# A change to a kernel

A Trainium2 kernel in raw Bass. Each change is traced through the code before it is run; then its result is given, and at the end why.

## The inputs

From the reference program:

~~~python
D_MODEL = 1024
BATCH = 1
SEQ = 512
DEPTH = 1
GRID_W = 64
CTX_LEN = 256
N_MIXERS = 2
N_CONV_LAYERS = (DEPTH + N_MIXERS - 1) // N_MIXERS
N_DELTA_LAYERS = DEPTH // N_MIXERS
CONV_WIDTH = 31
DN_HEADS = 8
DN_HEAD_DIM = D_MODEL // DN_HEADS
DN_SHORT_CONV = 5
DN_CHUNK = 64
N_DIRS = 2
DN_QKV = 3 * D_MODEL
DN_IN = 4 * D_MODEL + 2 * N_DIRS * DN_HEADS
FFN_HIDDEN = 4 * D_MODEL
EPS = 1e-6
DEPTH_2 = 2
N_DIFF_HEADS = 6
DIFF_HEAD_DIM = 64
DIFF_V_DIM = 2 * DIFF_HEAD_DIM
N_FOURIER_GROUPS = 4
FOURIER_GROUP_DIM = 64
ATTN_QK_W = N_DIFF_HEADS * 2 * DIFF_HEAD_DIM
ATTN_V_W = N_DIFF_HEADS * DIFF_V_DIM
FOURIER_W = N_FOURIER_GROUPS * FOURIER_GROUP_DIM
EVEN_IN_W = 2 * ATTN_QK_W + ATTN_V_W + FOURIER_W
EVEN_MIX_W = ATTN_V_W + FOURIER_W
CONV_K = 3
N_EXPERTS = 16
EC_CAPACITY_FACTOR = 2
D_EXPERT = 1024
ROPE_BASE = 10000.0
Q_BLOCK = 128
N_EVEN = (DEPTH_2 + 1) // 2
N_ODD = DEPTH_2 // 2
_drawn_inputs = setup_inputs
def setup_inputs(seed=0):
    out = dict(first_inputs(seed))
    for name, value in second_inputs(seed + 1).items():
        if name != "x":
            out[name + "_2"] = value
    return out
def setup_inputs(seed=0):
    import zlib
    import numpy as np
    out = dict(_drawn_inputs(seed))
    spreads = {}
    factors = {'norm1_g': 8.0,
     'norm2_g': 4.751,
     'conv_b_pw1': 8.0,
     'conv_b_dw': 6.403,
     'conv_ln_g': 8.0,
     'conv_ln_b': 8.0,
     'conv_b_pw2': 6.919,
     'norm_mix_2': 4.344,
     'norm_ffn_2': 5.709,
     'attn_q_norm_2': 8.0,
     'attn_k_norm_2': 8.0,
     'lam_q2_2': 3.125,
     'lam_k2_2': 2.686,
     'attn_subln_2': 8.0}
    for name, (base, spread) in spreads.items():
        noise = np.random.default_rng([zlib.crc32(name.encode()), seed]).standard_normal(out[name].shape)
        drawn = base * np.exp(spread * noise) if base else spread * noise
        out[name] = __import__('jax').numpy.asarray(drawn.astype(out[name].dtype))
    for name, factor in factors.items():
        out[name] = (out[name] * factor).astype(out[name].dtype)
    return out
~~~

## The kernel

This version passes the check below. Parts that the changes do not touch are left out, as marked.

~~~python
from contextlib import ExitStack
import numpy as np
import concourse.bass as bass
from concourse import mybir
F32 = mybir.dt.float32
ALU = mybir.AluOpType
ACT = mybir.ActivationFunctionType
AX = mybir.AxisListType
P = 128
D = 1024
DT = D // P
N = 512
NT = N // P
# ... lines 14 to 23 left out
QKW = HEADS * 2 * HD
E = 16
CAP = 2 * N // E
PAIRS = E // 2
# ... lines 28 to 47 left out
for _n, _w in (("ident", 128), ("ones_d", 128), ("ones_v", 128), ("ones_h", 128), ("rope", 128), ("dft_d", 256),
# ... lines 49 to 52 left out
def constants():
# ... lines 54 to 57 left out
    put("ident", np.eye(P))
# ... lines 59 to 80 left out
def block_kernel(nc, A, out):
# ... lines 82 to 87 left out
    def tiles(engines):
        t0 = len(tile_by)
        tile_by.extend(engines)
        return t0
    def add(src, release, slot=None):
        n = len(stream)
        stream.append((src, n % RING if slot is None else slot))
# ... lines 95 to 98 left out
    T_X = tiles(["dve"] * 8)
    T_V = tiles(["dve"] * 2)
    B_MOD = {0: add_mod(0)}
    T_PW1 = tiles(["act"] * 16)
# ... lines 103 to 111 left out
    T_PW2 = tiles(["act"] * 8)
    B_PW2 = [add(blk(A["conv_w_pw2"][0], 0, b * N), ("tile_done", T_PW2 + 4 * b + 4)) for b in range(2)]
    T_W1, T_W2, B_W1, B_W2 = {}, {}, {}, {}
    for half in range(2):
        T_W1[half] = tiles(["act"] * 16)
        T_W2[half] = tiles(["dve"] * 8)
# ... lines 118 to 122 left out
        for nh in range(2):
            for kq in range(2):
                B_W2[half].append(add(blk(A["mlp_w2"][0], half * 2048 + kq * D, nh * N),
                                      ("tile_done", T_W2[half] + 4 * nh + 4)))
    T_C = tiles(["dve"] * 8)
    B_IN = []
    units = []
    IN_ORDER = [[("q", i) for i in range(4)],
                [("q", 4), ("q", 5), ("k", 0), ("k", 1), ("c", 0), ("c", 1)],
                [("k", i) for i in range(2, 6)] + [("c", i) for i in range(2, 6)],
                [("v", i) for i in range(NT + CT)],
                [("w", i) for i in range(NT + CT)] + [("f", 0), ("f", 1)]]
    in_tiles = []
    for b, order in enumerate(IN_ORDER):
        for kind, i in order:
            t = tiles(["dve" if kind == "f" else "act"])
            in_tiles.append((b, kind, i, t))
            if kind in "qkc":
                units.append((kind, i, t))
        assert (len(stream) - 58) < 5 and len(stream) >= 58
        B_IN.append(add(blk(A["attn_w_in_2"][0], 0, b * N), ("tile_done", t + 1), 4 + b % 2))
    T_F1 = tiles(["dve"] * 4)
    T_F2 = tiles(["dve"] * 2)
    B_CS = add(blk(A["dft_n"], 0, 0), ("tile_done", T_F2 + 2), 5)
    T_WO = tiles(["dve"] * 8)
    B_WO = [add(blk(A["attn_w_out_2"][0], 0, b * N), ("tile_done", T_WO + 4 * b + 4), 4 + b) for b in range(2)]
    FIRST = len(stream)
# ... lines 150 to 161 stand in the diff
            T_O[j] = tiles(["act", "dve", "dve"])
    for half in range(2):
        last = T_O[4 * half + 3]
        for pos, part in enumerate((1, 2, 0)):
            order_o.append((part, half))
            add(blk(A["conv_w_in_2"][0], 0, part * D + half * N), ("tile_done", last + pos + 1))
    T_OO = tiles(["dve"] * 8)
    for b in range(2):
        add(blk(A["conv_w_out_2"][0], 0, b * N), ("tile_done", T_OO + 4 * b + 4))
    add_route(1)
    T_OUT = tiles(["dve"] * 8)
# ... lines 173 to 179 left out
    for n, (src, slot) in enumerate(stream):
# ... lines 181 to 189 left out
    tile_free = []
    for e in tile_by:
        count[e] += 1
        tile_free.append((e, count[e]))
    with ExitStack() as ctx:
        def sb(name, shape, dt=F32):
            return ctx.enter_context(nc.sbuf_tensor(name, shape, dt))
        S = {}
# ... lines 198 to 200 left out
        psum = ctx.enter_context(nc.psum_tensor("psum", [P, 8, 512], F32))
        STAT, MISC = 6, 7
        ring = sb("ring", [P, RING * BLK])
        xT = sb("xT", [P, DT, N])
        hT = sb("hT", [P, DT, N])
# ... lines 206 to 224 left out
        rw = sb("rw", [P, 2, DT, E])
        small = sb("small", [P, 32])
        logits = sb("logits", [P, NT, E])
        aff = sb("aff", [P, NT, E])
        pos = sb("pos", [P, NT, E])
        top8 = sb("top8", [E, 8])
# ... lines 231 to 233 left out
        ident, cos, sin = const("ident"), const("cos"), const("sin")
# ... lines 235 to 245 left out
        x_tok = hT[:, :, :].rearrange("p a b -> p (a b)").rearrange("p (t d) -> p t d", t=NT)
# ... lines 247 to 255 left out
        vtok = carve(ring, 2 * BLK, NT + CT, QKW)
# ... lines 257 to 261 left out
        dft1 = carve(arena, 4096, NT, 512)
# ... lines 263 to 271 left out
        h_tok = carve(arena, 0, NT, D)
        xsT = carve(arena, 4096, DT, P)
        sel = carve(arena, 5120, NT, 2, CAP)
        gsel = carve(arena, 5632, NT, 2, CAP)
# ... lines 276 to 280 left out
        lgT, affT, left = (carve(arena, 10752 + N * m, N)[0:E, :] for m in range(3))
        out_tok = carve(arena, 0, NT, D)
        landed = [sem(f"landed{i}") for i in range(RING)]
        for name in (
            "vec_in", "x_in", "ctx_in", "const_in", "small_in", "stored",
            "tile_done", "act_free", "dve_free", "act_link", "dve_link", "pool_link", "pads_zero",
            "tap_ready", "tap_added", "c_silu", "mod_row", "mod_row_sb", "mod_turned", "mod_raw_ready", "mod_ready",
            "sq_ready", "sq_used", "rms_ready", "scaled", "h_ready",
            "u_ready", "conv_done", "mean_done", "mean_sb", "centered",
            "x_pw2", "x_moe", "gains", "hid_ready", "lam_sum", "lam_exp", "qk_in",
# ... lines 291 to 293 left out
            "soft_exp", "aff_ready", "pos_ready", "acc_zero",
# ... lines 295 to 299 left out
        FREE = {"act": S["act_free"], "dve": S["dve_free"]}
        def emptied(t0):
            return lambda j: (FREE[tile_free[t0 + j][0]], tile_free[t0 + j][1])
# ... lines 303 to 310 left out
        NORM1, LN, NORM2, FINAL, CTXN, MIX0, FFN0, MIX1, FFN1 = range(9)
        BIASED = {NORM1: 0, LN: 1, NORM2: 2, CTXN: 3, MIX0: 4, FFN0: 5, MIX1: 6, FFN1: 7}
        block = ctx.enter_context(nc.Block())
        @block.sync
        def _(sp):
            def load(n):
                src, slot = stream[n]
# ... lines 318 to 320 left out
                sp.dma_start(slot_ap(slot), src).then_inc(landed[slot], 16)
            def load_experts(layer):
# ... lines 323 to 331 left out
                with sp.Fori(0, PAIRS) as i:
# ... lines 333 to 336 left out
                    for m, (w, half, name, value) in enumerate(plan):
                        sp.wait_ge(S[name], value)
                        for e in range(2):
                            slot = (s0 + 2 * m + e) % RING
                            src = w[bass.ds(2 * i + e, 1), :, :, half * N:(half + 1) * N]
                            sp.dma_start(slot_ap(slot), src.rearrange("e p k n -> p (e k) n"))\
# ... lines 343 to 349 left out
            for n in range(FIRST, SECOND):
                if prev_of[n] is not None and n < FIRST + RING:
                    sp.wait_ge(S["down_done"], 2 * PAIRS + 1)
                    src, slot = stream[n]
                    sp.dma_start(slot_ap(slot), src).then_inc(landed[slot], 16)
# ... lines 355 to 357 left out
            for t in range(NT):
                sp.wait_ge(*emptied(T_OUT)(2 * t + 1))
                sp.dma_start(out[0, t * P:(t + 1) * P, :], out_tok[:, t, :]).then_inc(S["stored"], 16)
            sp.wait_ge(S["stored"], 16 * NT)
        @block.gpsimd
        def _(pool):
# ... lines 364 to 373 left out
            def mod_bias(rnd):
                a, r = divmod(rnd, 3)
# ... lines 376 to 378 left out
                for m, v in enumerate(slots):
# ... lines 380 to 395 left out
            for m, j in enumerate(POOL_CONV):
# ... lines 397 to 406 left out
            mod_bias(2)
            made.append(len(made) + 1)
            pool.tensor_tensor(gain[:, 7, :], modv[:, 0, 16:24], vecT[:, COL["b_pw2"]:COL["b_pw2"] + 8], ALU.mult)\
                .then_inc(S["gains"], 1)
            make_gain(1, 0, 32, ("norm2_g", 0))
            for rnd in range(3, 9):
                mod_bias(rnd)
                if rnd == 5:
                    make_gain(2, 1, 8, ("mix_g", 0))
                    make_gain(3, 2, 8, ("mix_g", 0))
                    make_gain(4, 1, 32, ("ffn_g", 0))
# ... lines 418 to 424 stand in the diff
            S_ = S
            g0 = [("c", 0), ("c_2", 8), ("norm2_g", 32), ("norm1_g", 24), ("conv_b_pw1", 48), ("conv_b_dw", 64),
                  ("conv_ln_g", 72), ("conv_ln_b", 80), ("conv_b_pw2", 88)]
            n_vec = 0
            def rows(dst, src):
                nonlocal n_vec
                act.dma_start(dst, src).then_inc(S_["vec_in"], 16)
                n_vec += 1
            for name, at in g0:
                w = A[name].shape[1] // P
                rows(vec_rows[at:at + w, 0, :], A[name][0].rearrange("(r p) -> r p", p=P))
# ... lines 436 to 442 left out
            for m, name in enumerate(("attn_q_norm_2", "attn_k_norm_2")):
# ... lines 444 to 448 left out
            rows(vec_rows[48:128, 2, :], taps[0:80])
            rows(vec_rows[0:128, 3, :], taps[80:208])
            rows(vec_rows[0:40, 4, :], taps[208:248])
            assert n_vec == N_VEC
            for m, name in enumerate(("lam_q1_2", "lam_k1_2", "lam_q2_2", "lam_k2_2")):
                act.dma_start(lam_in[:, m, :], A[name][0].partition_broadcast(P)).then_inc(S_["small_in"], 16)
            for layer in range(2):
                act.dma_start(rw[:, layer, :, :], A["router_w_2"][layer].rearrange("(k p) e -> p k e", p=P))\
                    .then_inc(S_["small_in"], 16)
            link_n = [0]
            def link(ins):
# ... lines 460 to 467 stand in the diff
                        act.wait_ge(S["sq_used"], g - 1)
                    act.activation(sq[:, g % 2, 0:width], src[:, j, :], ACT.Square).then_inc(S["sq_ready"], 1)
            def root(n, width=N):
                act.wait_ge(S["sq_used"], DT * n + DT)
                if n:
                    act.wait_ge(S["scaled"], DT * n)
                act.activation(rms[:, 0:width], psum[:, STAT, 0:width], ACT.Sqrt, bias=eps[:, 0:1])\
                    .then_inc(S["rms_ready"], 1)
            def shift(n, dst, bias, func=ACT.Identity):
                for j in range(DT):
                    act.wait_ge(S["scaled"], DT * n + j + 1)
                    act.activation(dst[:, j, :], dst[:, j, :], func, bias=bias[:, j:j + 1]).then_inc(S["h_ready"], 1)
            def mod_row(rnd):
                act.wait_ge(S["mod_row"], rnd + 1)
                act.activation(mod_rows[:, :], psum[:, MISC, :], ACT.Copy).then_inc(S["mod_row_sb"], 1)
            def mod_turned(rnd):
# ... lines 484 to 486 left out
                for m, c in enumerate(picks):
                    act.activation(mod_raw[:, rnd, m, :].rearrange("p (q j) -> p q j", q=4), view[:, :, :, c], ACT.Copy)\
# ... lines 489 to 493 left out
            act.wait_ge(FREE["dve"], T_V + 2)
# ... lines 495 to 497 left out
            squares(NORM1, xT, emptied(T_X))
# ... lines 499 to 502 left out
            shift(NORM1, hT, modv[:, 0, 0:8])
            def pw1(j):
                for m, dst in enumerate((glu_s, glu_a)):
                    t = T_PW1 + 2 * j + m
                    act.wait_ge(S["tile_done"], t + 1)
# ... lines 508 to 510 left out
                    act.activation(dst[:, j % 2, :], psum[:, t % 6, :], ACT.Sigmoid if m == 0 else ACT.Identity,
                                   bias=vecT[:, col:col + 1]).then_inc(FREE["act"], 1)
# ... lines 513 to 516 left out
            for m, j in enumerate(POOL_CONV):
                for k in range(TAPS):
# ... lines 519 to 533 left out
                    else:
                        act.activation(dst, u, ACT.Copy, scale=w).then_inc(S["tap_ready"], 1)
            act.wait_ge(S["mean_done"], 1)
            act.activation(tmp[:, 0, :], psum[:, STAT, :], ACT.Copy).then_inc(S["mean_sb"], 1)
            squares(LN, cv, lambda j: (S["centered"], j + 1))
            root(LN)
            shift(LN, hT, vecT[:, COL["ln_b"]:COL["ln_b"] + 8], ACT.Silu)
            act.wait_ge(S["gains"], 2)
            for j in range(DT):
                t = T_PW2 + j
                act.wait_ge(S["tile_done"], t + 1)
                if j >= 2:
# ... lines 546 to 552 stand in the diff
                .then_inc(S["ctx_in"], 16)
            for half in range(2):
                for m in range(16):
                    t = T_W1[half] + m
                    act.wait_ge(S["tile_done"], t + 1)
                    act.activation(hid[:, m, :], psum[:, t % 6, :], ACT.Relu).then_inc(FREE["act"], 1)
                    if m in (3, 7, 11):
                        mod_row(3 + 3 * half + m // 4)
                    if m in (4, 8, 12):
                        mod_turned(3 + 3 * half + m // 4 - 1)
            squares(FINAL, xT, emptied(T_W2[1]))
            root(FINAL)
            squares(CTXN, xcT, emptied(T_C), NC)
            root(CTXN, NC)
            shift(CTXN, hcT, modv[:, 2, 0:8])
            squares(MIX0, xT, lambda j: (S["scaled"], DT * FINAL + j + 1))
            root(MIX0)
            shift(MIX0, hT, modv[:, 1, 0:8])
            act.wait_ge(S["lam_sum"], 2)
            act.activation(lam[:, 2:4], lam[:, 0:2], ACT.Exp).then_inc(S["lam_exp"], 1)
            def unit_in(u):
                kind, i, t = units[u]
                w = NC if kind == "c" else N
                act.wait_ge(S["tile_done"], t + 1)
# ... lines 577 to 580 left out
                act.activation(qs[:, u % 4, 0:w], psum[:, t % 6, 0:w], ACT.Copy).then_inc(S["qk_in"], 1)
                act.activation(sq[:, u % 2, 0:w], psum[:, t % 6, 0:w], ACT.Square).then_inc(FREE["act"], 1)
# ... lines 583 to 589 left out
            for b, kind, i, t in in_tiles:
# ... lines 591 to 595 left out
                elif kind in "vw":
# ... lines 597 to 599 left out
                    act.wait_ge(S["tile_done"], t + 1)
                    if kind == "v":
                        dst, src = vtok[:, i, 0:N], psum[:, t % 6, :]
                    else:
                        dst, src = vtok[:, i, N:QKW], psum[:, t % 6, 0:QKW - N]
                    act.activation(dst, src, ACT.Copy).then_inc(FREE["act"], 1)
# ... lines 606 to 614 left out
            def turn_in(it):
# ... lines 616 to 619 left out
                act.activation(aT[:, 0:4, m * P:(m + 1) * P], psum[:, 6, :].rearrange("p (a b) -> p a b", a=4),
                               ACT.Copy).then_inc(S["aT_sb"], 1)
                act.activation(aT[:, 4:6, m * P:(m + 1) * P], psum[:, 7, 0:256].rearrange("p (a b) -> p a b", a=2),
                               ACT.Copy).then_inc(S["aT_sb"], 1)
            def head_out(h):
# ... lines 625 to 627 left out
                act.activation(o_sb, psum[:, 7, :], ACT.Copy).then_inc(S["o_in"], 1)
# ... lines 629 to 633 left out
            for it in range(4 * HEADS):
                if it + 1 < 4 * HEADS:
                    exps(it + 1)
                if it and it % 4 == 0:
                    head_out(it // 4 - 1)
                if it > 4 and it % 4 == 1:
                    head_root(it // 4 - 1)
                turn_in(it)
            head_out(HEADS - 1)
            head_root(HEADS - 1)
            squares(FFN0, xT, emptied(T_WO))
# ... lines 645 to 652 stand in the diff
                    act.wait_ge(S["gathered"], 2 * n + 1)
                    act.activation(xsT[:, 0:4, :], psum[:, 6, :].rearrange("p (a b) -> p a b", a=4), ACT.Copy)\
                        .then_inc(S["xs_act"], 1)
                    act.wait_ge(S["gate_done"], 2 * n + 1)
                    act.wait_ge(S["a_ready"], 2 * n + 1)
                    act.activation(sil[:, 0, :], psum[:, 0, :], ACT.Silu).then_inc(S["sil_ready"], 1)
                    act.wait_ge(S["gselT_done"], n + 2)
                    act.activation(gselT, psum[:, 6, :], ACT.Copy).then_inc(S["gselT_sb"], 1)
                    act.wait_ge(S["gate_done"], 2 * n + 2)
                    act.activation(sil[:, 1, :], psum[:, 1, :], ACT.Silu).then_inc(S["sil_ready"], 1)
                    act.wait_ge(S["aT_done"], 2 * n + 1)
                    act.activation(aeT[:, 0:4, :], psum[:, 6, :].rearrange("p (a b) -> p a b", a=4), ACT.Copy)\
                        .then_inc(S["aT_act"], 1)
                    act.wait_ge(S["down_done"], 2 * n + 2)
                    act.activation(y_sb[:, 0:N], psum[:, 4, :], ACT.Copy).then_inc(S["y_act"], 1)
            softmax(0)
            experts(0)
            squares(MIX1, xT, lambda j: (S["x_moe"], j + 1))
            root(MIX1)
            act.wait_ge(S["mod_ready"], 9)
            shift(MIX1, hT, modv[:, 3, 0:8])
            for j in range(DT):
                t = T_O[j]
                act.wait_ge(S["tile_done"], t + 1)
                if j >= 2:
                    act.wait_ge(*emptied(T_O[j - 2] + 1)(0))
                act.activation(cg[:, j % 2, :], psum[:, t % 6, :], ACT.Copy).then_inc(FREE["act"], 1)
            squares(FFN1, xT, emptied(T_OO))
            root(FFN1)
            shift(FFN1, hT, modv[:, 3, 24:32])
# ... lines 683 to 685 left out
        def _(pe):
            def begin(t):
                if t >= 6:
                    e, v = tile_free[t - 6]
                    pe.wait_ge(FREE[e], v)
                return psum[:, t % 6, :]
            def dense(t, w, col, src, kts, width=N, start=True, stop=True, ready=None):
                bank = psum[:, t % 6, :]
                for k in range(kts):
                    if ready is not None:
                        pe.wait_ge(*(ready(k) if callable(ready) else (S[ready[0]], ready[1] + k + 1)))
                    ins = pe.matmul(bank[:, 0:width], w[:, k, col:col + P], src(k), start=start and k == 0,
                                    stop=stop and k == kts - 1)
                return ins
            def turn_tile(t, parts, ready=None):
                bank = begin(t)
                if ready is not None:
                    pe.wait_ge(*ready)
                for m, (src, p) in enumerate(parts):
# ... lines 705 to 714 stand in the diff
                                    stop=j == DT - 1)
                    ins.then_inc(S["sq_used"], 1)
            def mod_gemv(rnd):
                ws = [arrived(pe, n) for n in B_MOD[rnd]]
                if rnd == 0:
                    pe.wait_ge(S["c_silu"], 1)
                else:
                    pe.wait_ge(S["mod_raw_ready"], rnd)
                for k in range(DT):
                    for q in range(4):
                        ins = pe.matmul(psum[32 * q:32 * q + 32, MISC, :], cpad[:, k, :], ws[q][:, k, :],
                                        start=k == 0, stop=k == DT - 1, skip_group_check=True)
                ins.then_inc(S["mod_row"], 1)
            def mod_turn(rnd):
                pe.wait_ge(S["mod_row_sb"], rnd + 1)
                for j in range(4):
                    ins = pe.transpose(psum[:, MISC, j * P:(j + 1) * P], mod_rows[:, j * P:(j + 1) * P], ident)
# ... lines 732 to 736 left out
            for j in range(DT):
                turn_tile(T_X + j, [(x_tok[:, t, j * P:(j + 1) * P], P) for t in range(NT)])
            pe.wait_ge(S["vec_in"], 16 * N_VEC)
            turn_tile(T_V, [(vec_rows[0:VEC_ROWS[g], g, :], VEC_ROWS[g]) for g in range(4)])
            turn_tile(T_V + 1, [(vec_rows[0:VEC_ROWS[4], 4, :], VEC_ROWS[4])])
            norm_stat(NORM1)
            mod_gemv(0)
            mod_turn(0)
            def pw1(j):
                ws = B_PW1[j // 4]
                for m in range(2):
                    t = T_PW1 + 2 * j + m
                    begin(t)
                    w = arrived(pe, ws[m])
                    dense(t, w, (j % 4) * P, lambda k: hT[:, k, :], DT,
                          ready=("h_ready", 0) if j == 0 and m == 0 else None).then_inc(S["tile_done"], 1)
# ... lines 753 to 760 left out
            pe.wait_ge(S["rms_ready"], 1)
            n_dve = n_pool = 0
            for m, j in enumerate(CONV_ORDER):
                if j in POOL_CONV:
                    n_pool += 1
                    pe.wait_ge(S["tap_added"], TAPS * n_pool)
                else:
                    n_dve += 1
                    pe.wait_ge(S["conv_done"], n_dve)
                ins = pe.matmul(psum[:, STAT, :], const("ones_d"), cv[:, j, :], start=m == 0, stop=m == DT - 1)
            ins.then_inc(S["mean_done"], 1)
            pe.wait_ge(S["mean_sb"], 1)
            norm_stat(LN)
            for j in range(DT):
                t = T_PW2 + j
                begin(t)
# ... lines 777 to 783 stand in the diff
                    begin(t)
                    w = arrived(pe, B_W1[half][m // 4])
                    dense(t, w, (m % 4) * P, lambda k: hT[:, k, :], DT,
                          ready=("h_ready", 16) if (half, m) == (0, 0) else None).then_inc(S["tile_done"], 1)
                    if m in (3, 7, 11):
                        mod_gemv(3 + 3 * half + m // 4)
                    if m in (4, 8, 12):
                        mod_turn(3 + 3 * half + m // 4 - 1)
                for nh in range(2):
                    for kq in range(2):
                        w = arrived(pe, B_W2[half][2 * nh + kq])
                        for j in range(4):
                            t = T_W2[half] + 4 * nh + j
                            if kq == 0:
                                begin(t)
                            ins = dense(t, w, j * P, lambda k: hid[:, 8 * kq + k, :], DT, start=kq == 0, stop=kq == 1,
# ... lines 800 to 809 stand in the diff
                w = NC if units[u][0] == "c" else N
                pe.wait_ge(FREE["act"], tile_free[units[u][2]][1])
                if u:
                    pe.wait_ge(S["qk_rms"], u)
                else:
                    pe.wait_ge(S["rms_ready"], MIX0 + 1)
                pe.matmul(psum[:, STAT, 0:w], const("ones_h"), sq[:, u % 2, 0:w], start=True, stop=True)\
                    .then_inc(S["qk_stat"], 1)
            rotated = [0]
            def unit_rotate(u):
                if units[u][0] == "c":
# ... lines 821 to 829 left out
            first = True
            for b, kind, i, t in in_tiles:
                begin(t)
                w = arrived(pe, B_IN[b])
                if kind in "qkf":
                    col = {"q": i * P, "k": QKW + i * P, "f": 2 * QKW + QKW + i * P}[kind] - b * N
                    ins = dense(t, w, col, lambda k: hT[:, k, :], DT, ready=("h_ready", 32) if first else None)
                    first = False
                elif kind == "c":
                    ins = dense(t, w, QKW + i * P - b * N, lambda k: hcT[:, k, :], DT, width=NC)
                else:
                    width = N if kind == "v" else QKW - N
                    for k in range(DT):
                        src = hT[:, k, i * P:(i + 1) * P] if i < NT else hcT[:, k, (i - NT) * P:(i - NT + 1) * P]
                        ins = pe.matmul(psum[:, t % 6, 0:width], src, w[:, k, 0:width], start=k == 0, stop=k == DT - 1)
                ins.then_inc(S["tile_done"], 1)
# ... lines 846 to 857 left out
            for t in range(NT):
                begin(T_F1 + t)
                pe.wait_ge(*emptied(in_tiles[-1][3])(0))
                for ft in range(2):
                    ins = pe.matmul(psum[:, (T_F1 + t) % 6, 256 * ft:256 * ft + 256], fT[:, ft, t * P:(t + 1) * P],
                                    const("dft_d"), start=ft == 0, stop=ft == 1, skip_group_check=True)
                ins.then_inc(S["tile_done"], 1)
            w = arrived(pe, B_CS)
            for ft in range(2):
                begin(T_F2 + ft)
                pe.wait_ge(*emptied(T_F1)(3))
                for m in range(2 * NT):
                    t, part = m % NT, m // NT
                    ins = pe.matmul(psum[:, (T_F2 + ft) % 6, :], dft1[:, t, 256 * ft + P * part:256 * ft + P * part + P],
                                    w[:, m, :], start=m == 0, stop=m == 2 * NT - 1)
                ins.then_inc(S["tile_done"], 1)
            for e in ("act", "dve"):
                pe.wait_ge(FREE[e], [v for x, v in tile_free[:T_F2 + 2] if x == e][-1])
            pe.wait_ge(S["qk_done"], len(units))
            def scores(it):
                h, m = divmod(it, 4)
# ... lines 879 to 881 left out
                for c, lo, hi, bank, at in ((0, N, NK, 1, 0), (1, 0, N, 2, 0), (0, 0, N, 0, 0), (1, N, NK, 1, 256)):
                    if at:
                        pe.wait_ge(S["score_half"], it + 1)
                    ins = pe.matmul(psum[:, banks + bank, at:at + hi - lo], qT[64 * c:64 * c + 64, h, m * P:(m + 1) * P],
                                    kT[64 * c:64 * c + 64, h, lo:hi], start=True, stop=True, skip_group_check=True)
                    if bank == 1:
                        ins.then_inc(S["scores" if at else "score_half"], 1)
            def attn_turn(it):
# ... lines 890 to 894 left out
                for k in range(6):
                    if k == 4 and it and it % 4 == 0:
                        pe.wait_ge(S["o_in"], 2 * (it // 4))
                    ins = pe.transpose(psum[:, 6 + k // 4, (k % 4) * P:(k % 4 + 1) * P],
                                       attn[:, it % 2, k * P:(k + 1) * P], ident)
# ... lines 900 to 919 left out
                    head_stat(it // 4 - 1)
                attn_turn(it)
            values(HEADS - 1)
            head_stat(HEADS - 1)
            for j in range(DT):
                t = T_WO + j
                if j == 0:
                    pe.wait_ge(S["aT_sb"], 8 * HEADS)
                    pe.wait_ge(S["o_rms"], HEADS)
                    pe.wait_ge(S["o_ready"], HEADS)
                else:
# ... lines 931 to 969 stand in the diff
                    n = i + PAIRS * layer
                    def pair(m):
                        got = []
                        for e in range(2):
                            slot = (s0 + 2 * m + e) % RING
                            before = MOE_LOADS[layer][slot]
                            pe.wait_ge(landed[slot], 32 * i + 16 * (before + (2 * m + e) // RING + 1))
                            got.append(slot_ap(slot))
                        return got
                    def products(bank, m, src, name):
                        wa, wb = pair(m)
                        for k in range(DT):
                            for e, w in enumerate((wa, wb)):
                                ins = pe.matmul(psum[64 * e:64 * e + 64, bank, :], src[:, k, 64 * e:64 * e + 64],
                                                w[:, k, :], start=k == 0, stop=k == DT - 1, skip_group_check=True)
# ... lines 985 to 987 left out
                    for fj in range(DT):
                        for tt in range(NT):
                            ins = pe.matmul(psum[:, 6 + fj // 4, (fj % 4) * P:(fj % 4 + 1) * P],
                                            h_tok[:, tt, fj * P:(fj + 1) * P],
                                            sel[:, tt, :, :].rearrange("p a b -> p (a b)"),
                                            start=tt == 0, stop=tt == NT - 1)
# ... lines 994 to 1000 left out
                    for tt in range(NT):
                        ins = pe.transpose(psum[:, 6, tt * P:(tt + 1) * P],
                                           gsel[:, tt, :, :].rearrange("p a b -> p (a b)"), ident)
# ... lines 1004 to 1008 left out
                    for half in range(2):
                        pe.wait_ge(S["a_ready"], 2 * n + 2 + half)
                        for j in range(4):
                            ins = pe.transpose(psum[:, 6 + half, j * P:(j + 1) * P],
                                               act_e[:, half, j * P:(j + 1) * P], ident)
# ... lines 1014 to 1030 left out
            norm_stat(MIX1)
            oo = FIRST
            def mixed_at(k):
                return emptied(T_O[k] + 2)(0)
            for j in range(DT):
                for m in range(3):
                    t = T_O[j] + m
                    begin(t)
                    w = arrived(pe, oo + 3 * (j // 4) + m)
                    dense(t, w, (j % 4) * P, lambda k: hT[:, k, :], DT,
                          ready=("h_ready", 8 * BIASED[MIX1]) if (j, m) == (0, 0) else None)\
                        .then_inc(S["tile_done"], 1)
            for j in range(DT):
                t = T_OO + j
                begin(t)
# ... lines 1046 to 1052 stand in the diff
                tt, half = divmod(m, 2)
                turn_tile(T_OUT + m, [(xT[:, 4 * half + j, tt * P:(tt + 1) * P], P) for j in range(4)],
                          ready=(S["x_moe"], 16))
        @block.vector
        def _(dve):
            link_n = [0]
            def link(ins):
                link_n[0] += 1
                ins.then_inc(S["dve_link"], 1)
                dve.wait_ge(S["dve_link"], link_n[0])
            def scale(n, src, dst, gains, width=N):
                if n:
                    dve.wait_ge(S["scaled"], DT * n)
                dve.wait_ge(S["rms_ready"], n + 1)
                link(dve.reciprocal(rstd[:, 0:width], rms[:, 0:width]))
                for j in range(DT):
                    ins = dve.scalar_tensor_tensor(out=dst[:, j, :], in0=src[:, j, :], scalar=gains[:, j:j + 1],
                                                   in1=rstd[:, 0:width], op0=ALU.mult, op1=ALU.mult)
# ... lines 1071 to 1073 left out
            def add_to_x(t, g, j):
                dve.wait_ge(S["tile_done"], t + 1)
                dve.scalar_tensor_tensor(out=xT[:, j, :], in0=psum[:, t % 6, :], scalar=g[:, j:j + 1],
                                         in1=xT[:, j, :], op0=ALU.mult, op1=ALU.add).then_inc(FREE["dve"], 1)
            for name in ("a_ready", "y_dve", "acc_added"):
                dve.sem_inc(S[name], 1)
            for j in range(DT):
                dve.wait_ge(S["tile_done"], T_X + j + 1)
                dve.tensor_copy(xT[:, j, :], psum[:, (T_X + j) % 6, :]).then_inc(FREE["dve"], 1)
            dve.wait_ge(S["tile_done"], T_V + 1)
# ... lines 1084 to 1088 left out
            ins.then_inc(FREE["dve"], 1)
            dve.wait_ge(S["tile_done"], T_V + 2)
            dve.tensor_copy(vecT[:, 4 * P:4 * P + VEC_ROWS[4]], psum[:, (T_V + 1) % 6, 0:VEC_ROWS[4]])\
                .then_inc(FREE["dve"], 1)
            dve.wait_ge(FREE["dve"], T_V + 2)
# ... lines 1094 to 1103 left out
            scale(NORM1, xT, hT, gain[:, 0, :])
            def glu(j):
                dve.wait_ge(*emptied(T_PW1 + 2 * j)(1))
# ... lines 1107 to 1139 left out
            scale(LN, cv, hT, vec("ln_g"))
            for j in range(DT):
                dve.wait_ge(FREE["act"], tile_free[T_PW2 + j][1])
                dve.tensor_tensor(xT[:, j, :], xT[:, j, :], tmp[:, j % 2, :], ALU.add).then_inc(S["x_pw2"], 1)
            dve.wait_ge(S["gains"], 3)
            scale(NORM2, xT, hT, gain[:, 1, :])
            for half in range(2):
                for m in range(16):
                    dve.wait_ge(FREE["act"], tile_free[T_W1[half] + m][1])
# ... lines 1149 to 1151 left out
            for j in range(DT):
                t = T_C + j
                dve.wait_ge(S["tile_done"], t + 1)
                dve.tensor_copy(xcT[:, j, :], psum[:, t % 6, 0:NC]).then_inc(FREE["dve"], 1)
            scale(FINAL, xT, xT, vec("final_g"))
            dve.wait_ge(FREE["dve"], tile_free[T_C + 7][1])
            dve.wait_ge(S["gains"], 8)
            scale(CTXN, xcT, hcT, gain[:, 3, :], NC)
            scale(MIX0, xT, hT, gain[:, 2, :])
# ... lines 1161 to 1192 left out
            for b, kind, i, t in in_tiles:
                if kind == "f":
                    dve.wait_ge(S["tile_done"], t + 1)
                    dve.tensor_copy(fT[:, i, :], psum[:, t % 6, :]).then_inc(FREE["dve"], 1)
            for t in range(NT):
                dve.wait_ge(S["tile_done"], T_F1 + t + 1)
                dve.tensor_copy(dft1[:, t, :], psum[:, (T_F1 + t) % 6, :]).then_inc(FREE["dve"], 1)
            for ft in range(2):
                dve.wait_ge(S["tile_done"], T_F2 + ft + 1)
                dve.tensor_copy(hT[:, HEADS + ft, :], psum[:, (T_F2 + ft) % 6, :]).then_inc(FREE["dve"], 1)
# ... lines 1203 to 1227 left out
            def head_norm(h):
                dve.wait_ge(S["o_rms"], h + 1)
                link(dve.reciprocal(rstd[:, :], rms[:, :]))
                dve.scalar_tensor_tensor(out=hT[:, h, :], in0=o_sb, scalar=gqk[:, 2:3], in1=rstd[:, :], op0=ALU.mult,
                                         op1=ALU.mult).then_inc(S["o_ready"], 1)
                dve.wait_ge(S["o_ready"], h + 1)
            softmax_max(0)
            for it in range(4 * HEADS):
                if it + 1 < 4 * HEADS:
                    softmax_max(it + 1)
                combine(it)
                if it > 4 and it % 4 == 1:
                    head_norm(it // 4 - 1)
            head_norm(HEADS - 1)
            for j in range(DT):
# ... lines 1243 to 1262 stand in the diff
                link(dve.tensor_reduce(small[:, 20:24], aff[:, :, :], AX.X, ALU.add))
# ... lines 1264 to 1272 stand in the diff
                link(dve.tensor_scalar(affT[:, :], left[:, :], 0.0, None, ALU.is_lt))
# ... lines 1274 to 1283 stand in the diff
                def each(src, i):
                    return src[:, :, bass.ds(2 * i, 2)].unsqueeze(3).to_broadcast([P, NT, 2, CAP])
                with dve.Fori(0, PAIRS) as i:
                    n = i + PAIRS * layer
                    dve.wait_ge(S["gselT_done"], n + 1)
                    dve.tensor_tensor(sel, iota, each(pos, i), ALU.is_equal).then_inc(S["sel_ready"], 1)
                    dve.wait_ge(S["sel_ready"], n + 1)
                    dve.tensor_tensor(gsel, sel, each(aff, i), ALU.mult).then_inc(S["gsel_ready"], 1)
                    dve.wait_ge(S["gathered"], 2 * n + 2)
                    dve.tensor_copy(xsT[:, 4:8, :], psum[:, 7, :].rearrange("p (a b) -> p a b", a=4))\
                        .then_inc(S["xs_dve"], 1)
# ... lines 1295 to 1304 left out
                    for fj in range(DT):
                        dve.wait_ge(S["scattered"], 8 * n + fj + 1)
                        dve.tensor_tensor(hT[:, fj, :], hT[:, fj, :], psum[:, 6 + fj % 2, :], ALU.add)\
# ... lines 1308 to 1310 left out
                for j in range(DT):
                    dve.scalar_tensor_tensor(out=xT[:, j, :], in0=hT[:, j, :], scalar=modv[:, v, 40 + j:41 + j],
                                             in1=xT[:, j, :], op0=ALU.mult, op1=ALU.add).then_inc(S["x_moe"], 1)
# ... lines 1314 to 1316 left out
            scale(MIX1, xT, hT, gain[:, 5, :])
            dve.memset(zpad[:, 0:1], 0.0)
            link(dve.memset(zpad[:, N + 1:N + 2], 0.0))
            for j in range(DT):
                t = T_O[j]
                dve.wait_ge(S["tile_done"], t + 2)
                dve.wait_ge(FREE["act"], tile_free[t][1])
                dve.tensor_tensor(zpad[:, 1:N + 1], psum[:, (t + 1) % 6, :], cg[:, j % 2, :], ALU.mult)\
                    .then_inc(FREE["dve"], 1)
                dve.wait_ge(FREE["dve"], tile_free[t + 1][1])
# ... lines 1327 to 1333 left out
                dve.wait_ge(S["tile_done"], t + 3)
                dve.tensor_tensor(mixed[:, j, :], psum[:, (t + 2) % 6, :], zc, ALU.mult).then_inc(FREE["dve"], 1)
            for j in range(DT):
                add_to_x(T_OO + j, modv[:, 3, 16:24], j)
            scale(FFN1, xT, hT, gain[:, 6, :])
            route_all(1)
            experts(1)
            for m in range(8):
                tt, half = divmod(m, 2)
                t = T_OUT + m
                dve.wait_ge(S["tile_done"], t + 1)
                dve.tensor_copy(out_tok[:, tt, half * N:(half + 1) * N], psum[:, t % 6, :]).then_inc(FREE["dve"], 1)
# ... lines 1346 to 1365 left out
~~~

## The check

Each version is built for the chip and then run in the instruction-level simulator with its race detector on. The run must end, and the outputs must be finite and agree with the reference within bounds. A version can fail by a data race, a semaphore race, a deadlock, NaN or inf, wrong values, a read of memory that it has not written, or a refusal by the build. The simulator fills memory that was never written with NaN and refuses most reads of bytes that still belong to an earlier tile.

## Change 1, to the kernel above

~~~diff
--- before.py
+++ after.py
@@ -150,12 +150,14 @@
     assert FIRST % RING == 0
     T_O = {}
     order_o = []
-    T_R, T_H = {}, {}
+    T_LOG, T_H, T_AFF, T_POS = {}, {}, {}, {}
     def add_route(layer):
-        logits_t = tiles(["dve"])
-        T_H[layer] = tiles(["dve"] * 8)
-        turns = tiles(["dve"] * 3)
-        T_R[layer] = [logits_t, turns, turns + 1, turns + 2]
+        T_LOG[layer] = tiles(["dve"])
+        first = tiles(["act"] * 4)
+        T_AFF[layer] = tiles(["dve"])
+        then = tiles(["act"] * 4)
+        T_H[layer] = [first + m for m in range(4)] + [then + m for m in range(4)]
+        T_POS[layer] = tiles(["dve"])
     add_route(0)
     for half in range(2):
         for j in range(4 * half, 4 * half + 4):
@@ -418,7 +420,7 @@
             make_gain(5, 3, 8, ("mix_g", 8))
             make_gain(6, 3, 32, ("ffn_g", 8))
             for layer in range(2):
-                pool.wait_ge(*emptied(T_H[layer])(7))
+                pool.wait_ge(*emptied(T_H[layer][7])(0))
                 pool.memset(hT[:, :, :], 0.0).then_inc(S["acc_zero"], 1)
         @block.scalar
         def _(act):
@@ -460,8 +462,8 @@
                 link_n[0] += 1
                 ins.then_inc(S["act_link"], 1)
                 act.wait_ge(S["act_link"], link_n[0])
-            def squares(n, src, ready, width=N):
-                for j in range(DT):
+            def squares(n, src, ready, width=N, js=range(DT)):
+                for j in js:
                     g = DT * n + j
                     act.wait_ge(*ready(j))
                     if g >= 2:
@@ -546,7 +548,7 @@
                     act.wait_ge(S["x_pw2"], j - 1)
                 act.activation(tmp[:, j % 2, :], psum[:, t % 6, :], ACT.Identity, bias=gain[:, 7, j:j + 1],
                                scale=modv[:, 0, 16 + j:17 + j]).then_inc(FREE["act"], 1)
-            squares(NORM2, xT, lambda j: (S["x_pw2"], j + 1))
+                squares(NORM2, xT, lambda j: (S["x_pw2"], j + 1), js=[j])
             root(NORM2)
             shift(NORM2, hT, modv[:, 0, 24:32])
             act.dma_start(ctx_tok[:, :, :], A["ctx_2"][0].rearrange("(t p) d -> p t d", p=P))\
@@ -645,8 +647,13 @@
             root(FFN0)
             shift(FFN0, hT, modv[:, 1, 24:32])
             def softmax(layer):
-                act.wait_ge(*emptied(T_R[layer][1])(0))
+                act.wait_ge(*emptied(T_LOG[layer])(0))
                 act.activation(aff[:, :, :], logits[:, :, :], ACT.Exp).then_inc(S["soft_exp"], 1)
+                for m, t in enumerate(T_H[layer]):
+                    tt, half = divmod(m, 2)
+                    act.wait_ge(S["tile_done"], t + 1)
+                    act.activation(h_tok[:, tt, half * N:(half + 1) * N], psum[:, t % 6, :], ACT.Copy)\
+                        .then_inc(FREE["act"], 1)
             def experts(layer):
                 with act.Fori(0, PAIRS) as i:
                     n = i + PAIRS * layer
@@ -705,10 +712,10 @@
                     w = src.shape[-1]
                     ins = pe.transpose(bank[0:w, m * P:m * P + p], src, ident[0:p, 0:p])
                 ins.then_inc(S["tile_done"], 1)
-            def norm_stat(n, width=N):
-                if n:
-                    pe.wait_ge(S["rms_ready"], n)
-                for j in range(DT):
+            def norm_stat(n, width=N, js=range(DT)):
+                for j in js:
+                    if n and j == 0:
+                        pe.wait_ge(S["rms_ready"], n)
                     g = DT * n + j
                     pe.wait_ge(S["sq_ready"], g + 1)
                     ins = pe.matmul(psum[:, STAT, 0:width], const("ones_d"), sq[:, g % 2, 0:width], start=j == 0,
@@ -777,7 +784,8 @@
                 w = arrived(pe, B_PW2[j // 4])
                 dense(t, w, (j % 4) * P, lambda k: hT[:, k, :], DT,
                       ready=("h_ready", 8) if j == 0 else None).then_inc(S["tile_done"], 1)
-            norm_stat(NORM2)
+                norm_stat(NORM2, js=[j - 1] if j else [])
+            norm_stat(NORM2, js=[DT - 1])
             for half in range(2):
                 for m in range(16):
                     t = T_W1[half] + m
@@ -800,10 +808,11 @@
                                         ready=("hid_ready", 16 * half + 8 * kq) if nh == 0 and j == 0 else None)
                             if kq == 1:
                                 ins.then_inc(S["tile_done"], 1)
+                                norm_stat(FINAL, js=[4 * nh + j - 1] if half == 1 and nh + j else [])
+            norm_stat(FINAL, js=[DT - 1])
             pe.wait_ge(S["ctx_in"], 16)
             for j in range(DT):
                 turn_tile(T_C + j, [(ctx_tok[:, t, j * P:(j + 1) * P], P) for t in range(CT)])
-            norm_stat(FINAL)
             norm_stat(CTXN, NC)
             norm_stat(MIX0)
             def unit_stat(u):
@@ -931,39 +940,34 @@
                     begin(t)
                 w = arrived(pe, B_WO[j // 4])
                 dense(t, w, (j % 4) * P, lambda k: hT[:, k, :], DT).then_inc(S["tile_done"], 1)
-            norm_stat(FFN0)
+                norm_stat(FFN0, js=[j - 1] if j else [])
+            norm_stat(FFN0, js=[DT - 1])
             def route(layer):
                 n = FFN0 if layer == 0 else FFN1
-                t = T_R[layer][0]
+                t = T_LOG[layer]
                 begin(t)
                 for k in range(DT):
                     pe.wait_ge(S["h_ready"], 8 * BIASED[n] + k + 1)
-                    ins = pe.matmul(psum[0:E, t % 6, :], rw[:, layer, k, :], hT[:, k, :], start=k == 0, stop=k == DT - 1)
+                    for tt in range(NT):
+                        ins = pe.matmul(psum[:, t % 6, tt * E:(tt + 1) * E], hT[:, k, tt * P:(tt + 1) * P],
+                                        rw[:, layer, k, :], start=(k, tt) == (0, 0),
+                                        stop=k == DT - 1, skip_group_check=True)
                 ins.then_inc(S["tile_done"], 1)
                 for m in range(8):
+                    if m == 4:
+                        turn_tile(T_AFF[layer], [(aff[:, tt, :], P) for tt in range(NT)],
+                                  ready=(S["aff_ready"], layer + 1))
                     tt, half = divmod(m, 2)
-                    turn_tile(T_H[layer] + m, [(hT[:, 4 * half + j, tt * P:(tt + 1) * P], P) for j in range(4)])
-                t = T_R[layer][1] - 1
-                pe.wait_ge(FREE["dve"], tile_free[T_R[layer][0]][1])
-                begin(t + 1)
+                    turn_tile(T_H[layer][m], [(hT[:, 4 * half + j, tt * P:(tt + 1) * P], P) for j in range(4)])
+                pe.wait_ge(S["pos_ready"], layer + 1)
+                begin(T_POS[layer])
                 for m in range(NT):
-                    ins = pe.transpose(psum[:, (t + 1) % 6, m * E:(m + 1) * E], lgT[:, m * P:(m + 1) * P],
-                                       ident[0:E, 0:E])
-                ins.then_inc(S["tile_done"], 1)
-                pe.wait_ge(S["aff_ready"], layer + 1)
-                begin(t + 2)
-                for m in range(NT):
-                    ins = pe.transpose(psum[0:E, (t + 2) % 6, m * P:(m + 1) * P], aff[:, m, :], ident)
-                ins.then_inc(S["tile_done"], 1)
-                pe.wait_ge(S["pos_ready"], layer + 1)
-                begin(t + 3)
-                for m in range(NT):
-                    ins = pe.transpose(psum[:, (t + 3) % 6, m * E:(m + 1) * E], left[:, m * P:(m + 1) * P],
+                    ins = pe.transpose(psum[:, T_POS[layer] % 6, m * E:(m + 1) * E], left[:, m * P:(m + 1) * P],
                                        ident[0:E, 0:E])
                 ins.then_inc(S["tile_done"], 1)
             def experts(layer):
                 s0 = 0 if layer == 0 else SECOND % RING
-                t = T_R[layer][3]
+                t = T_POS[layer]
                 for e in ("act", "dve"):
                     pe.wait_ge(FREE[e], [v for x, v in tile_free[:t + 1] if x == e][-1])
                 with pe.Fori(0, PAIRS) as i:
@@ -1046,7 +1050,8 @@
                 w = arrived(pe, oo + 6 + j // 4)
                 dense(t, w, (j % 4) * P, lambda k: mixed[:, k, :], DT,
                       ready=mixed_at if j == 0 else None).then_inc(S["tile_done"], 1)
-            norm_stat(FFN1)
+                norm_stat(FFN1, js=[j - 1] if j else [])
+            norm_stat(FFN1, js=[DT - 1])
             route(1)
             experts(1)
             for m in range(8):
@@ -1243,20 +1248,12 @@
                 add_to_x(T_WO + j, modv[:, 1, 16:24], j)
             scale(FFN0, xT, hT, gain[:, 4, :])
             def route_all(layer):
-                t = T_R[layer][1] - 1
                 lt = logits[:, :, :]
                 def wide(ap):
                     return ap.unsqueeze(2).to_broadcast([P, NT, E])
-                t0 = T_R[layer][0]
-                dve.wait_ge(S["tile_done"], t0 + 1)
-                dve.tensor_copy(lgT[:, :], psum[0:E, t0 % 6, :]).then_inc(FREE["dve"], 1)
-                for m in range(8):
-                    tt, half = divmod(m, 2)
-                    dve.wait_ge(S["tile_done"], T_H[layer] + m + 1)
-                    dve.tensor_copy(h_tok[:, tt, half * N:(half + 1) * N], psum[:, (T_H[layer] + m) % 6, :])\
-                        .then_inc(FREE["dve"], 1)
-                dve.wait_ge(S["tile_done"], t + 2)
-                ps = psum[:, (t + 1) % 6, 0:NT * E].rearrange("p (a b) -> p a b", a=NT)
+                t = T_LOG[layer]
+                dve.wait_ge(S["tile_done"], t + 1)
+                ps = psum[:, t % 6, 0:NT * E].rearrange("p (a b) -> p a b", a=NT)
                 link(dve.tensor_reduce(small[:, 16:20], ps, AX.X, ALU.max))
                 dve.tensor_tensor(lt, ps, wide(small[:, 16:20]), ALU.subtract).then_inc(FREE["dve"], 1)
                 dve.wait_ge(S["soft_exp"], layer + 1)
@@ -1264,9 +1261,10 @@
                 link(dve.reciprocal(small[:, 24:28], small[:, 20:24]))
                 dve.tensor_tensor(aff[:, :, :], aff[:, :, :], wide(small[:, 24:28]), ALU.mult)\
                     .then_inc(S["aff_ready"], 1)
-                dve.wait_ge(S["tile_done"], t + 3)
-                dve.tensor_copy(left[:, :], psum[0:E, (t + 2) % 6, :]).then_inc(FREE["dve"], 1)
-                dve.wait_ge(FREE["dve"], tile_free[t + 2][1])
+                t = T_AFF[layer]
+                dve.wait_ge(S["tile_done"], t + 1)
+                dve.tensor_copy(left[:, :], psum[0:E, t % 6, :]).then_inc(FREE["dve"], 1)
+                dve.wait_ge(*emptied(t)(0))
                 for r in range(CAP // 8):
                     link(dve.max(top8[:, :], left[:, :]))
                     link(dve.match_replace(left[:, :], top8[:, :], left[:, :], -1.0))
@@ -1274,10 +1272,11 @@
                 link(dve.tensor_tensor_scan(lgT[:, :], one[0:E, :].to_broadcast([E, N]), affT[:, :], 0.0, ALU.mult,
                                             ALU.add))
                 dve.tensor_tensor(left[:, :], lgT[:, :], affT[:, :], ALU.mult).then_inc(S["pos_ready"], 1)
-                dve.wait_ge(S["tile_done"], t + 4)
-                dve.tensor_copy(pos[:, :, :], psum[:, (t + 3) % 6, 0:NT * E].rearrange("p (a b) -> p a b", a=NT))\
+                t = T_POS[layer]
+                dve.wait_ge(S["tile_done"], t + 1)
+                dve.tensor_copy(pos[:, :, :], psum[:, t % 6, 0:NT * E].rearrange("p (a b) -> p a b", a=NT))\
                     .then_inc(FREE["dve"], 1)
-                dve.wait_ge(FREE["dve"], tile_free[t + 3][1])
+                dve.wait_ge(*emptied(t)(0))
                 dve.wait_ge(S["acc_zero"], layer + 1)
             def experts(layer):
                 iota = const("iota").unsqueeze(1).unsqueeze(1).to_broadcast([P, NT, 2, CAP])
~~~

### Trace

1. Hunks in diff order.
 - `add_route`: tile order becomes LOG(dve), four H(act), AFF(dve), four H(act), POS(dve): 11 tiles instead of 12. All later tile numbers move.
 - Pool: waits on `T_H[layer][7]`, now an act tile, before the memset of `hT`.
 - `squares` and `norm_stat` gain `js`. `squares(NORM2)` moves into the PW2 loop.
 - ACT `softmax`: waits on LOG, then copies eight H banks into `h_tok`, incrementing `act_free`.
 - PE: norm statistics of NORM2, FINAL, FFN0 and FFN1 are interleaved with the dense tiles. `route` computes logits token-major in one bank, with the AFF transpose between H3 and H4.
 - DVE `route_all`: reads logits from PSUM directly. The `lgT` copy and the `h_tok` copies are gone, and AFF and POS tiles are renamed.

2. Tile numbering. Let LOG = L. Then H0..H3 = L+1..L+4, AFF = L+5, H4..H7 = L+6..L+9 and POS = L+10. PE issues LOG, m=0..3, AFF at `if m == 4`, m=4..7, POS. The `tile_done` order therefore equals the numbering, and `t + 1` is the right value for each consumer. DVE increments `dve_free` in the order LOG, AFF, POS; ACT increments `act_free` in the order H0..H7. Both match the counts in `tile_free`.

3. Can the route cycle? H4 (L+6) needs LOG freed, H5 needs H0 freed, POS needs H3 (L+4) freed. AFF needs L-1, a T_WO or T_OO tile freed by `add_to_x`, plus `aff_ready`.
 - DVE: LOG, FREE, waits `soft_exp`, `aff_ready`, waits AFF.
 - ACT: waits LOG freed, Exp (`soft_exp`), H0..H7.
 - PE: LOG, H0..H3, waits `aff_ready`, AFF, H4..H7, waits `pos_ready`.
 `soft_exp` comes before any H copy, so DVE's work up to `pos_ready` needs no H copy. POS depends on DVE work needing only AFF. The graph has no loop.

4. Logit matmuls. `hT[:, k, tt*P:...]` is [128,128] stationary and `rw[:, layer, k, :]` is [128,16] moving, giving 16 columns at `tt*E`: tokens by experts, as `ps` reads them. Does one start for four column groups lose sums? At (0,0) the bits of the bank clear and columns 0..15 are written. At (0,1) columns 16..31 have clear bits, so they are overwritten. At k=1 all bits are set and the products add; k=7 ends the sums. The Trainium skill's PSUM page gives this as a working idiom for disjoint columns. M=128 covers all four quadrants. Within 64 of 512 columns nothing leaves the bank.

5. DVE softmax. `tensor_reduce` over the last axis of [128,4,16] gives `small[:, 16:20]`, linked. The subtract has one PSUM operand and one SBUF operand, which is legal. `logits` is written before FREE, which ACT awaits. LOG's bank is not needed afterwards.

6. The removed `lgT` copy: who writes `lgT` before a read? PE no longer reads it. The first printed reader is the final multiply, after `tensor_tensor_scan(lgT...)` writes all of it. `left` is written from AFF: `turn_tile` uses w=16, p=128, so `bank[0:16, m*128:m*128+128]` for m=0..3 fills [16,512]. The wait `emptied(t)(0)` precedes the `max`.

7. `h_tok` now comes from ACT. m=0 is tt 0, columns 0..511; m=7 is tt 3, columns 512..1023. Every quarter is filled. Do PE gathers see it? `experts` waits, for both engines, the last free value in `tile_free[:T_POS+1]`, which for act is H7's. Is an older tenant of arena 0..4095 still in use? ACT starts after LOG is emptied. LOG's matmuls follow all PE attention or T_OO reads, and DVE's LOG work follows its own earlier arena work. In layer 1 the layer 0 gathers fed `x_moe`, then MIX1, then T_O, so they are over. The carves in left-out lines do not matter to that chain.

8. Pool memset of `hT`. Its wait is H7 freed by ACT, which implies H7's transposes are done. PE completes in program order, so LOG and H0..H6 have read `hT` too. AFF and POS do not read `hT`. DVE still waits `acc_zero` before accumulating.

9. NORM2 interleave (n=2, g=16+j). ACT j=0: drain tile 0, wait `x_pw2` 1, wait `sq_used` 15 (LN ended at 16), write square 16. PE: dense 0, dense 1, `norm_stat` js=[0], which waits `rms_ready` 2 (LN's root) and `sq_ready` 17. ACT needs only tile 0 and DVE's add for that. Middle, j=4: ACT needs `sq_used` 19, meaning statistic g=18, issued by PE after dense 3. Last: PE does js=[7] after the loop, ACT supplies it after dense 7. `begin` for j=6 needs tile j=0 drained, done long before. No cycle.

10. FINAL interleave (n=3). With half 1, kq 1: (nh,j)=(0,0) gives [], (0,1) gives [0], (0,3) gives [2], (1,0) gives [3], (1,3) gives [6]; then js=[7]. All eight appear once, in order, start at 0 and stop at 7. The first waits `rms_ready` 3 (NORM2's root) and `sq_ready` 25. ACT gives that after its W1 drains, whose tiles PE finished, and after DVE frees W2[1]+0; that tile is counted before the statistic wait. The DVE line for W2 is left out, but `emptied(T_W2[1])` is the same wait as earlier. T_C now comes after FINAL's statistic; ACT and DVE need T_C only after FINAL's squares and adds.

11. FFN0 and FFN1. Statistic 0 after dense 1 needs `add_to_x` of tile 0 only. Is STAT bank 6 free of attention use? T_WO j=0 waits `aT_sb` 8*HEADS, `o_rms` and `o_ready`, before any FFN0 statistic. `norm_stat` j=0 also waits `rms_ready` 6. FFN1 waits 8, so MIX1's root has read the bank.

12. Could a split sum in bank 6 be cleared by dense starts? Those go to banks 0..5, and `mod_gemv` to 7; start clears one bank only. Interleaving open groups over different banks without a skip flag already occurs in the W2 loop, across four banks.

13. Shifted banks for T_O. Experts use fixed banks 0 to 7. T_O comes after `norm_stat(MIX1)`, whose squares wait `x_moe`, after the last scatter accumulation, which depends on the drained `y` halves. The new residue of t modulo 6 therefore meets only drained banks. Stream releases are written through `last` and `T_OO`, so they follow the new numbers.

14. Names: `T_R` has no printed user left, `T_H` is a list indexed with [7], and `norm_stat(CTXN, NC)` still passes width positionally. Left-out lines cannot be checked.

15. Weighing. No step left a fault open. The riskiest new access is ACT's write of `h_tok`, closed by its wait on LOG emptied before and by the PE `experts` wait over both engines after; next is the shared-bank logit sum, closed by its single start. The forecast is a pass, with residual risk in unseen lines.

Verdict before the run: it passes the check (chance of passing: 87 in 100).

### Result

The version passed the check.

## Why change 1 passed

A near version deadlocked:

~~~text
DeadlockException: Deadlock detected!
simulate(): machine quiescent with 17 timeline(s) still parked — deadlock:
  Core 0: PE waits for ACT, ACT waits for PE.
  The program has branches, so an instruction said to be still to come may never run.
  Core 0: PE is stuck at I-2351 (Matmult, kernel.py:721): sq_ready (Sem127) is 16 and must be >= 17. ACT I-1063 (Activation, kernel.py:471) would add 1, but comes 13 instruction
~~~

From that version to this one:

~~~diff
--- before.py
+++ after.py
@@ -463,6 +463,6 @@
                 ins.then_inc(S["act_link"], 1)
                 act.wait_ge(S["act_link"], link_n[0])
-            def squares(n, src, ready, width=N):
-                for j in range(DT):
+            def squares(n, src, ready, width=N, js=range(DT)):
+                for j in js:
                     g = DT * n + j
                     act.wait_ge(*ready(j))
@@ -549,5 +549,5 @@
                 act.activation(tmp[:, j % 2, :], psum[:, t % 6, :], ACT.Identity, bias=gain[:, 7, j:j + 1],
                                scale=modv[:, 0, 16 + j:17 + j]).then_inc(FREE["act"], 1)
-            squares(NORM2, xT, lambda j: (S["x_pw2"], j + 1))
+                squares(NORM2, xT, lambda j: (S["x_pw2"], j + 1), js=[j])
             root(NORM2)
             shift(NORM2, hT, modv[:, 0, 24:32])
@@ -951,5 +951,6 @@
                     for tt in range(NT):
                         ins = pe.matmul(psum[:, t % 6, tt * E:(tt + 1) * E], hT[:, k, tt * P:(tt + 1) * P],
-                                        rw[:, layer, k, :], start=k == 0, stop=k == DT - 1, skip_group_check=True)
+                                        rw[:, layer, k, :], start=(k, tt) == (0, 0),
+                                        stop=k == DT - 1, skip_group_check=True)
                 ins.then_inc(S["tile_done"], 1)
                 for m in range(8):
~~~

The easiest place to break is the PW2 section. PE now issues `norm_stat(NORM2, js=[j - 1] if j else [])` between dense tiles, so it needs a square before the later tiles exist. ACT must therefore square x inside its own PW2 loop. The line that keeps this right is `squares(NORM2, xT, lambda j: (S["x_pw2"], j + 1), js=[j])`.

The near version called `squares(NORM2, ...)` only after that loop. NORM1 and LN each give 8 squares, so `sq_ready` stands at 16. After dense 1, PE waits for the 17th. ACT has drained tiles 0 and 1 and, at j = 2, waits for `tile_done` of a tile that PE issues only after that statistic. This is the message's "sq_ready (Sem127) is 16 and must be >= 17" and "PE waits for ACT, ACT waits for PE". The ACT instruction that would add 1 lies later in the same queue.

Here ACT squares j = 0 right after draining tile 0, needing only `x_pw2` 1 and `sq_used` 15, so PE always gets its square. The last hunk, `start=(k, tt) == (0, 0)`, is not part of this deadlock: it mends a separate fault in the logit sums (a start at each `tt` clears the bits of the earlier columns, so their k = 0 products are overwritten at k = 1), which the near version never reached because PE had stopped in the PW2 section. The rule, that a wait must not need a signal standing behind a wait on the waiter's own later work, comes from the code's order and the message.

The trace in hindsight. The forecast was right. Step 9 decided it: "ACT needs only tile 0 and DVE's add for that." Its numbers recount: square g = 16, `sq_used` 15, `sq_ready` 17, `rms_ready` 2, and at j = 4 `sq_used` 19. Step 15 ranked the `h_tok` write and the logit sum as riskiest and left this order out.



Step 7 rests on left-out carves, step 10 on the left-out W2 line of DVE, and step 13 on unprinted expert lines for "fixed banks 0 to 7". The pass settles those doubts for the check, not for a chip.

To carry over. When a producer loop on one engine is interleaved with statistics that need another engine's results, check that the other engine issues each result before it waits on a tile that the first engine issues only after that statistic. Count the semaphore at the first interleaved trip.
